# A change to a kernel

A Trainium2 kernel in raw Bass for eight cores. Each change is traced through the code before it is run; then its result is given, and at the end why.

## The inputs

From the reference program:

~~~python
D_MODEL = 1024
BATCH = 8
SEQ = 8192
DEPTH = 1
DEC_BATCH = 16
DEC_SEQ = 32
CHUNK = 64
D_MIX = D_MODEL
D_POOL = D_MIX // 2
D_HG = D_MIX - D_POOL
POOL_WINDOWS = (2, 4, 8, 16)
N_POOL_GROUPS = len(POOL_WINDOWS)
POOL_GROUP = D_POOL // N_POOL_GROUPS
POOL_HIST = max(POOL_WINDOWS) - 1
HG_HEAD_DIM = 128
HG_HEADS = D_HG // HG_HEAD_DIM
D_IN = D_POOL + 4 * D_HG
D_FF = -(-8 * D_MODEL // (3 * 256)) * 256
EPS = 1e-6
def setup_inputs(seed: int = 0) -> dict:
    key = jax.random.key(seed)
    ks = jax.random.split(key, 20)
    f32 = jnp.float32
    def nrm(k, shape, scale):
        return jax.random.normal(k, shape, f32) * scale
    return {
        "x_prompt": nrm(ks[0], (BATCH, SEQ, D_MODEL), 1.0),
        "x_sample": nrm(ks[1], (DEC_BATCH, DEC_SEQ, D_MODEL), 1.0),
        "cache_pool": nrm(ks[2], (DEPTH, DEC_BATCH, POOL_HIST, D_POOL), 1.0),
        "state_hgrn": nrm(ks[3], (DEPTH, DEC_BATCH, HG_HEADS, HG_HEAD_DIM, HG_HEAD_DIM), 0.5),
        "g_pre_mix": 1.0 + nrm(ks[4], (DEPTH, D_MODEL), 0.05),
        "w_in": nrm(ks[5], (DEPTH, D_MODEL, D_IN), D_MODEL ** -0.5),
        "w_pool": nrm(ks[6], (DEPTH, N_POOL_GROUPS, POOL_GROUP, POOL_GROUP), POOL_GROUP ** -0.5),
        "pool_scale": 1.0 + nrm(ks[7], (DEPTH, D_POOL), 0.05),
        "lb_logits": nrm(ks[8], (DEPTH + 1, D_HG), 0.5),
        "g_hg_norm": 1.0 + nrm(ks[9], (DEPTH, HG_HEAD_DIM), 0.05),
        "w_out": nrm(ks[10], (DEPTH, D_MIX, D_MODEL), D_MIX ** -0.5),
        "g_post_mix": 1.0 + nrm(ks[11], (DEPTH, D_MODEL), 0.05),
        "g_pre_ffn": 1.0 + nrm(ks[12], (DEPTH, D_MODEL), 0.05),
        "w_gate": nrm(ks[13], (DEPTH, D_MODEL, D_FF), D_MODEL ** -0.5),
        "w_up": nrm(ks[14], (DEPTH, D_MODEL, D_FF), D_MODEL ** -0.5),
        "w_down": nrm(ks[15], (DEPTH, D_FF, D_MODEL), D_FF ** -0.5),
        "g_post_ffn": 1.0 + nrm(ks[16], (DEPTH, D_MODEL), 0.05),
    }
~~~

## The kernel

This version passes the check below. Parts that the changes do not touch are left out, as marked.

~~~python
from contextlib import ExitStack
import numpy as np
import concourse.bass as bass
import concourse.mybir as mybir
from concourse.bass_utils import run_bass_kernel_spmd
F32 = mybir.dt.float32
BF16 = mybir.dt.bfloat16
AF = mybir.ActivationFunctionType
ALU = mybir.AluOpType
D = 1024
DIN = 2560
DFF = 2816
NFC = DFF // 128
SEQ = 8192
TT = 512
NT_FULL = SEQ // TT
CH = 32
EPS = 1e-6
NSLOT = 4
# ... lines 20 to 22 left out
RD = float(D) ** 0.5
RH = float(128) ** 0.5
# ... lines 25 to 29 left out
    maskneg = np.where((s // CH == t // CH) & (s <= t), -1.0, 0.0).astype(np.float32)
    band = np.zeros((128, 4, 128), np.float32)
    band0 = np.zeros((128, 4, 128), np.float32)
    bandp = np.zeros((128, 4, 16), np.float32)
# ... lines 34 to 39 left out
    bands_s = np.zeros((64, 2, 4, 64), np.float32)
# ... lines 41 to 50 left out
def ns(t):
    return 1 if t == 0 else 4
def pt(t):
    return 64 if t == 0 else 128
def tk(t):
# ... lines 56 to 61 stand in the diff
def w_units(t, b):
    if b in ("q", "f"):
        return [("W", t, b, i) for i in range(4)]
# ... lines 65 to 78 stand in the diff
    cast = [("N1C", t, j) for j in range(ns(t))]
    tr = [("N1T", t, j) for j in range(ns(t))]
# ... lines 81 to 85 left out
    return out
# ... lines 87 to 93 stand in the diff
        side.setdefault(int(first + k * step), []).extend(it)
def merge(main, side):
    out = []
    for k, it in enumerate(main):
        out.append(it)
        out += side.get(k, [])
    for k in sorted(side):
        if k >= len(main):
# ... lines 102 to 174 stand in the diff
    for fc in range(NFC):
# ... lines 176 to 179 left out
    side = {}
    t1, t2 = p + 1, p + 2
# ... lines 182 to 194 left out
    if t2 <= NT:
        side.setdefault(2, []).append(("XL", t2))
# ... lines 197 to 205 stand in the diff
    t1, t2 = p + 1, p + 2
    main = []
    side = {}
# ... lines 209 to 216 stand in the diff
            side.setdefault(2 * j + 5, []).append(("N2S", t1, j))
            side.setdefault(2 * j + 7, []).append(("N2C", t1, j))
# ... lines 219 to 221 left out
    for k, (nh, b) in enumerate(((0, 0), (0, 1), (0, 2), (1, 0), (1, 1), (1, 2))):
# ... lines 223 to 230 left out
        for j in range(4):
# ... lines 232 to 236 left out
            if b == 2 and nh == 1:
# ... lines 238 to 244 stand in the diff
    return merge(main, side)
# ... lines 246 to 250 left out
    if it[0] in ("G", "U"):
# ... lines 252 to 255 left out
def place_blocks(items):
    num, keys, begin, end = {}, [], [], []
    for i, it in enumerate(items):
# ... lines 259 to 267 left out
    ins = {}
    for n, (key, rep) in enumerate(keys):
        free = end[n - NSLOT] + 1 if n >= NSLOT else 0
        assert free <= begin[n], (n, key, free, begin[n])
        if 2 <= n < NSLOT:
# ... lines 273 to 280 stand in the diff
    out = []
    for i, it in enumerate(items):
# ... lines 283 to 297 left out
    def wait_ge(self, sem, val):
        if val > self.top.get(sem.name, 0):
            self.top[sem.name] = val
            self.h.wait_ge(sem, val)
def build_program(NT=NT_FULL):
# ... lines 303 to 310 left out
    def sb(name, shape, dt):
        return stack.enter_context(nc.sbuf_tensor(name, list(shape), dt))
# ... lines 313 to 318 left out
    gpre_d = din("g_pre_mix", [D])
    win_d = din("w_in", [D, DIN])
    wpool_d = din("w_pool", [4, 128, 128])
    pscale_d = din("pool_scale", [512])
    lbl_d = din("lb_logits", [2, 512])
    ghg_d = din("g_hg_norm", [128])
    wout_d = din("w_out", [D, D])
    gpm_d = din("g_post_mix", [D])
    gffn_d = din("g_pre_ffn", [D])
# ... lines 328 to 331 left out
    cid_d = din("c_ident", [128, 128])
    cmk_d = din("c_maskneg", [128, 128])
    cbd_d = din("c_band", [128, 512])
    cb0_d = din("c_band0", [128, 512])
    cbp_d = din("c_bandp", [128, 64])
    cbs_d = din("c_bands_s", [64, 512])
# ... lines 338 to 347 left out
    xb = [sb(f"xb{i}", [128, 4, D], F32) for i in range(3)]
# ... lines 349 to 351 left out
    actF_p = sb("actF", [128, 8, TT], BF16)
# ... lines 353 to 355 left out
    sgg_p = sb("sgg", [128, 4, 512], BF16)
    ufp = sb("ufp", [128, 512], F32)
# ... lines 358 to 364 stand in the diff
    dec_p = sb("dec", [128, 4, 16], F32)
    dec_s = sb("dec_s", [128, 4, 2], F32)
    attm = sb("attm", [128, 4, 128], BF16)
    yhg = sb("yhg", [128, 512], BF16)
    yT_p = sb("yT", [128, 8, TT], BF16)
    hT_p = sb("hT", [128, NFC, TT], BF16)
# ... lines 371 to 380 stand in the diff
    band = sb("band", [128, 4, 128], BF16)
    bandp = sb("bandp", [128, 4, 16], BF16)
# ... lines 383 to 386 left out
    gpre, gffn, pscale = cst[:, 0:8], cst[:, 8:16], cst[:, 16:20]
    lbt = cst[:, 20:28].rearrange("p (a h) -> p a h", a=2)
# ... lines 389 to 395 stand in the diff
    u_s, hist, v_s, sgg_s = hT_p[0:64, 7, :], hT_p[0:64, 8, :], hT_p[0:64, 9, :], hT_p[0:64, 10, :]
    qf_s = late(11, 1)[:, 0:256].rearrange("p (h n) -> p h n", h=4)
    nkT_s = late(11, 1)[:, 256:512].rearrange("p (h n) -> p h n", h=4)
    band0 = late(12, 1).rearrange("p (g d) -> p g d", g=4)
    bands_s = late(13, 1)[0:64, :].rearrange("p (a g n) -> p a g n", a=2, g=4)
# ... lines 401 to 406 stand in the diff
    for it in items:
        k = it[0] + it[2] if it[0] == "W" else it[0]
        count[k] = count.get(k, 0) + 1
# ... lines 410 to 416 stand in the diff
        bank_prev[key] = on_bank.get(b)
        on_bank[b] = key
    for it in items:
        k = it[0]
        if k == "W":
            put(rotation["W"] % 3 if it[1] < 2 else (4, 7)[rotation["W"] % 2], it)
            rotation["W"] += 1
        elif k in ("G", "U"):
# ... lines 425 to 442 stand in the diff
            put(0, it)
        elif k == "WF":
# ... lines 445 to 450 left out
    for it in items:
        if it[0] in ("N1C", "N2C"):
# ... lines 453 to 456 left out
        if it[0] in ("N1S", "N2S", "FQ", "OS", "DQ"):
            jk_prev[it] = on_jk
            on_jk = it
    gate_no = {}
    for it in items:
# ... lines 462 to 467 stand in the diff
            ends[num[block_of(it)]] = it
# ... lines 469 to 471 left out
    for it in items:
# ... lines 473 to 481 left out
    names = ["const_dve", "const_act", "const_pool", "wpt_full", "wpt_evac",
# ... lines 483 to 495 stand in the diff
    ld_ring = [sem(f"ld_ring{i}") for i in range(NSLOT)]
# ... lines 497 to 514 left out
    def v_of(t, j):
        return v_s if t == 0 else v_bf[:, j, :]
    def sgg_of(t, j):
        return sgg_s if t == 0 else sgg_p[:, j, :]
    def qf_of(t):
        return qf_s if t == 0 else qf_p[:, :, :]
# ... lines 521 to 524 left out
    def S_of(t, c):
        return S_s[c] if t == 0 else S32[:, :, :]
# ... lines 527 to 533 stand in the diff
        return bank(key).bitcast(BF16)
# ... lines 535 to 573 left out
    def scratch(key):
# ... lines 575 to 578 left out
        if key[0] == "wgu":
# ... lines 580 to 585 stand in the diff
        return 24 + 4 * (no("OS", t, j) % 2)
    def block_no(it):
        return num[block_of(it)]
    def tensor_program(h):
        q = Mono(h)
        def take(key):
            if bank_prev[key] is not None:
                s_, v_ = evac_of(bank_prev[key])
                q.wait_ge(s_, v_)
        def weights(it):
# ... lines 596 to 601 left out
            if key[0] == "wout":
                q.wait_ge(S["fold_evac"], 4 * no("WF", key[1]))
            return ring[n % NSLOT]
        q.wait_ge(S["const_dve"], 1)
# ... lines 606 to 620 stand in the diff
                P = pt(t)
                a = "n1" if k == "N1T" else "n2"
# ... lines 623 to 647 left out
            elif k == "E":
                t, j = it[1], it[2]
# ... lines 650 to 655 stand in the diff
                    for g in range(4):
# ... lines 657 to 681 left out
            elif k == "A":
                t, j = it[1], it[2]
# ... lines 684 to 690 stand in the diff
                    ins = h.matmul(bv[0:P, hd, 0:P], nkT_of(t)[:, hd, cols], qf_of(t)[:, hd, cols],
# ... lines 692 to 707 stand in the diff
                P = pt(t)
                q.wait_ge(S["a_evac"], no("A", t, j))
                q.wait_ge(S["wv_evac"], no("W", t, "v", j))
                take(it)
                bv = bank(it).rearrange("p (h v) -> p h v", h=4)
                for hd in range(4):
                    ins = h.matmul(bv[0:P, hd, :], attm[0:P, hd, 0:P], v_of(t, j)[0:P, hd * 128:(hd + 1) * 128],
# ... lines 715 to 732 stand in the diff
                P = pt(t)
                q.wait_ge(S["oy_done"], no("OY", t, j))
# ... lines 735 to 749 left out
                ins.then_inc(S["f_full"], 1)
            elif k in ("G", "U"):
                t, fc = it[1], it[2]
                T = tk(t)
                q.wait_ge(S["n2t_evac"], no("N2T", t, ns(t) - 1))
                sv = weights(it)[:].rearrange("p (a k n) -> p a k n", a=2, k=8)
                take(it)
                lo = (fc % 2) * 128
                for kc in range(8):
# ... lines 759 to 775 left out
    def scalar_program(h):
# ... lines 777 to 781 left out
        def free_xn(it):
            prev = xn_prev[it]
# ... lines 784 to 794 stand in the diff
                                       scale=pscale[:, g:g + 1])
# ... lines 796 to 818 left out
            elif k == "W":
                t, b, i = it[1], it[2], it[3]
                P, T = pt(t), tk(t)
                q.wait_ge(S[f"w{b}_full"], no(*it))
                if b == "q":
# ... lines 824 to 832 stand in the diff
                    if t == 0 or (t == NT and i == 3):
                        if t > 0:
                            q.wait_ge(S["st_misc"], 64)
                        h.activation(ufp[0:P, :], bank(it)[0:P, :], AF.Copy).then_inc(S["ufp_done"], 1)
                    h.activation(u_of(t, i)[0:P, :], bank(it)[0:P, :], AF.Copy).then_inc(S["wu_evac"], 1)
# ... lines 838 to 855 left out
            elif k == "SB":
                c = it[2]
                q.wait_ge(S["ld_sh"], 32)
                h.activation(Sbf[c][:, :, :], S_s[c], AF.Copy).then_inc(S["sb_bf"], 1)
            elif k == "S" and it[1] > 0:
# ... lines 861 to 876 stand in the diff
                    ins = h.activation(junk[0:P, hd * 128:(hd + 1) * 128], bv[0:P, hd, :], AF.Square,
# ... lines 878 to 916 left out
            elif k == "DQ":
# ... lines 918 to 923 left out
                h.activation(junk[0:P, 0:512], bank(key)[0:P, :], AF.Square, accum_out=stat_of(t)[0:P, col:col + 1]).then_inc(
# ... lines 925 to 949 stand in the diff
            elif k in ("N1T", "N2T"):
# ... lines 951 to 956 left out
                h.tensor_tensor(dst[:, :, j * 128:j * 128 + P],
                                bank16(it).rearrange("p (c t) -> p c t", t=128)[:, :, 0:P],
                                g8.unsqueeze(2).to_broadcast([128, 8, P]), ALU.mult).then_inc(S[a + "_evac"], 1)
# ... lines 960 to 968 stand in the diff
                h.tensor_scalar(f[:, 0:T], f[:, 0:T], lc1[:, hd:hd + 1], lc0[:, hd:hd + 1], ALU.mult, ALU.add).then_inc(
                    S["ga_f"], 1)
                q.wait_ge(S["ga_f"], gn + 1)
                if gn > 0:
# ... lines 973 to 991 stand in the diff
            elif k == "A":
# ... lines 993 to 1006 stand in the diff
                elif chunk(t, j, c) > 0:
                    q.wait_ge(S["s_mul"], no(*it) - 1)
                    q.wait_ge(S["s_bf"], chunk(t, j, c))
                cg = 4 * j + c
                h.tensor_tensor(Sx, Sx, bank(("P", t, j, c)).rearrange("p (h v) -> p h v", h=4), ALU.subtract).then_inc(
# ... lines 1012 to 1058 left out
            elif k == "DQ":
# ... lines 1060 to 1063 left out
                if nh == 0:
# ... lines 1065 to 1067 left out
                    else:
                        q.wait_ge(S["f_x"], no("FR", min(t + 1, NT), 3))
                        if t >= 2:
                            q.wait_ge(S["d_x"], no("DX", t - 1, j))
                        dst = fb[:, j, :]
                    h.tensor_tensor(dst[0:P, :], bank(key)[0:P, :], gpf_bc[0:P, 0:512], ALU.mult).then_inc(
                        S["d_evac"], 1)
# ... lines 1075 to 1080 stand in the diff
                        S["d_evac"], 1)
# ... lines 1082 to 1091 left out
    def gpsimd_program(h):
# ... lines 1093 to 1098 left out
        h.memset(hist32, 0.0).then_inc(S["hist_zero"], 1)
        h.memset(mhalf, -0.5)
# ... lines 1101 to 1111 stand in the diff
                sv = ring[s][:]
# ... lines 1113 to 1128 left out
                elif key[0] == "wdn":
                    nh, b = key[1]
                    nf = nfc_of(b)
                    h.dma_start(out=sv[:, 0:nf * 512].rearrange("p (k n) -> p k n", k=nf),
                                in_=wd_d[b * 1024:b * 1024 + nf * 128, nh * 512:(nh + 1) * 512].rearrange(
# ... lines 1134 to 1142 stand in the diff
            elif k == "N1R":
                t = it[1]
                q.wait_ge(S["n1_sq"], no("N1S", t, ns(t) - 1))
# ... lines 1146 to 1154 left out
            elif k == "OS":
# ... lines 1156 to 1169 stand in the diff
                q.wait_ge(S["d_ss"], no(*it))
                h.tensor_tensor(stat_of(t)[0:P, 60 + j:61 + j], stat_of(t)[0:P, 56 + j:57 + j], mhalf[0:P, 0:1], ALU.pow).then_inc(
                    S["d_rstd"], 1)
                q.wait_ge(S["d_x"], no(*it))
                if t == 0:
                    h.dma_start(out=ys_d, in_=xs_sb[:, :]).then_inc(S["st_ys"], 16)
                else:
                    r0 = (t - 1) * TT + j * 128
                    h.dma_start(out=y_d[r0:r0 + 128, :], in_=x_of(t, j)).then_inc(st_y[t % 3][j], 16)
# ... lines 1179 to 1184 stand in the diff
            h.dma_start(out=dst, in_=src, allow_slow_non_contiguous=True).then_inc(S["ld_const"], 16)
        q.wait_ge(S["hist_zero"], 1)
        for c in range(2):
            h.dma_start(out=hist32[32 * c + 17:32 * c + 32, :], in_=cpool_d[c]).then_inc(S["ld_cpool"], 16)
# ... lines 1189 to 1191 left out
        for it in items:
# ... lines 1193 to 1213 left out
            elif k == "XL":
# ... lines 1215 to 1222 stand in the diff
            elif k == "SO":
                c = it[2]
                q.wait_ge(S["s_mul"], no("S", 0, 0, c))
                h.dma_start(out=nhs_d[c].rearrange("h k v -> k h v"), in_=S_s[c]).then_inc(S["st_misc"], 16)
# ... lines 1227 to 1237 left out
        q.wait_ge(S["st_misc"], 96)
        q.wait_ge(S["st_ys"], 16)
        for t in range(max(NT - 2, 1), NT + 1):
            for j in range(4):
# ... lines 1242 to 1253 stand in the diff
        def _(h):
# ... lines 1255 to 1276 left out
    consts = make_consts()
# ... lines 1278 to 1303 left out
~~~

## The check

Each version is built for the chip and then run in the instruction-level simulator with its race detector on. The run must end, and the outputs must be finite and agree with the reference within bounds. A version can fail by a data race, a semaphore race, a deadlock, NaN or inf, wrong values, a read of memory that it has not written, or a refusal by the build. The simulator fills memory that was never written with NaN and refuses most reads of bytes that still belong to an earlier tile.

## Change 1, to the kernel above

~~~diff
--- before.py
+++ after.py
@@ -56,6 +56,8 @@
     return 64 if t == 0 else TT
 def ncj(t):
     return pt(t) // CH
+def pair_of(t, k):
+    return range(2 * k, 2 * k + 2)
 def nfc_of(b):
     return 8 if b < 2 else 6
 WB = {"u": 0, "q": 1, "f": 2, "v": 3, "g": 4}
@@ -65,14 +67,10 @@
     return [("W", t, b, j) for j in range(ns(t))]
 def sub_pieces(t, j):
     if t == 0:
-        return [[("A", 0, 0), ("P", 0, 0, 0), ("P", 0, 0, 1)], [("S", 0, 0, 0), ("S", 0, 0, 1), ("O", 0, 0)],
-                [("Q", 0, 0, 0), ("Q", 0, 0, 1), ("OS", 0, 0)]]
-    out = [[("A", t, j), ("P", t, j, 0)], [("P", t, j, 1), ("S", t, j, 0)], [("O", t, j), ("Q", t, j, 0)],
-           [("P", t, j, 2), ("S", t, j, 1)], [("Q", t, j, 1)], [("P", t, j, 3), ("S", t, j, 2)],
-           [("Q", t, j, 2)], [("S", t, j, 3)], [("Q", t, j, 3), ("OS", t, j)]]
-    if t == 1 and j == 0:
-        out[2] = [("O", t, j)]
-    return out
+        return [[("A", 0, 0), ("P", 0, 0, 0)], [("S", 0, 0, 0), ("S", 0, 0, 1), ("O", 0, 0)],
+                [("Q", 0, 0), ("OS", 0, 0)]]
+    return [[("A", t, j), ("P", t, j, 0)], [("S", t, j, 0)], [], [("S", t, j, 1), ("P", t, j, 1)], [],
+            [("S", t, j, 2), ("O", t, j)], [], [("Q", t, j), ("S", t, j, 3)], [("OS", t, j)]]
 def norm1(t):
     out = [[("N1S", t, j)] for j in range(ns(t))]
     out += [[("N1R", t)]]
@@ -87,7 +85,7 @@
 def gates(t):
     out = []
     for h in range(4):
-        out += [[("GA", t, h)], [("GB", t, h)]]
+        out += [[("GA", t, h), ("GM", t, h)], [("GB", t, h)]]
     return out
 def spread(side, items, first, step):
     for k, it in enumerate(items):
@@ -102,73 +100,88 @@
             out += side[k]
     return out
 def mix2(t):
-    out = []
-    for j in range(ns(t)):
-        out.append([("E", t, j)])
-    for j in range(ns(t)):
-        out.append([("NK", t, j)])
+    out = [[("NK", t, 0)]]
     for j in range(ns(t)):
         pieces = sub_pieces(t, j)
         if j > 0:
             pieces[2] = pieces[2] + [("OY", t, j - 1)]
             pieces[4] = pieces[4] + [("TL", t, j - 1)]
+        if j + 1 < ns(t):
+            pieces[6] = pieces[6] + [("NK", t, j + 1)]
+        pieces[7] = pieces[7] + [("E", t, j)]
         out += pieces
+    out += [[], [], [("OY", t, ns(t) - 1)], [], [("TL", t, ns(t) - 1)]]
     return out
 def plan_start():
-    out = [("WPT",), ("N1S", 0, 0), ("N1R", 0), ("N1C", 0, 0), ("N1T", 0, 0)]
+    out = [("N1S", 0, 0), ("N1R", 0), ("N1C", 0, 0), ("N1T", 0, 0)]
     for grp in norm1(1):
         out += grp
-    out += w_units(0, "q") + w_units(1, "q")
+    out += [("LB",), ("WPT",)]
     for i in range(4):
         out += [("W", 0, "f", i), ("GA", 0, i), ("GB", 0, i)]
     for i in range(4):
         out += [("W", 1, "f", i), ("GA", 1, i), ("GB", 1, i)]
+    for t in (0, 1):
+        for i in range(4):
+            out += [("W", t, "q", i), ("GM", t, i)]
     out += w_units(0, "v") + w_units(1, "v")
-    out += [("NK", 0, 0), ("SB", 0, 0), ("SB", 0, 1)]
-    subs0 = sub_pieces(0, 0)
+    out += [("SB", 0, 0), ("SB", 0, 1), ("NK", 0, 0), ("NK", 1, 0)]
+    sub_s = sub_pieces(0, 0)
     subs = [sub_pieces(1, j) for j in range(4)]
     wg = w_units(0, "g") + w_units(1, "g")
     wu = w_units(0, "u") + w_units(1, "u")
-    for grp in subs0:
-        out += grp
-    out += [("SO", 0, 0), ("SO", 0, 1)]
-    out += [("NK", 1, j) for j in range(4)]
+    out += sub_s[0] + sub_s[1]
     for k, grp in enumerate(subs[0]):
         out += grp
+        if k == 0:
+            out += sub_s[2]
+        if k == 3:
+            out += [("SO", 0, 0), ("SO", 0, 1), ("OY", 0, 0)]
+        if k == 4:
+            out += [("TL", 0, 0)]
         if k < 5:
             out.append(wg[k])
-    out += [("OY", 0, 0), ("TL", 0, 0)]
+        if k == 6:
+            out.append(("NK", 1, 1))
     for k, grp in enumerate(subs[1]):
         out += grp
-        if k == 1:
+        if k == 2:
             out.append(("OY", 1, 0))
-        if k == 3:
+        if k == 4:
             out.append(("TL", 1, 0))
         if k < 5:
             out.append(wu[k])
-    out += [("UO", 0), ("E", 0, 0)]
+        if k == 6:
+            out.append(("NK", 1, 2))
+    out += [("UO", 0), ("HI",), ("E", 0, 0)]
     for k, grp in enumerate(subs[2]):
         out += grp
-        if k == 1:
+        if k == 2:
             out.append(("OY", 1, 1))
-        if k == 3:
+        if k == 4:
             out.append(("TL", 1, 1))
-        if k < 4:
-            out.append(("E", 1, k))
+        if k == 6:
+            out.append(("NK", 1, 3))
+        if k == 8:
+            out.append(("WF", 0))
+        if k in (1, 3, 5, 7):
+            out.append(("E", 1, k // 2))
     out += [("GAIN",)]
     for k, grp in enumerate(subs[3]):
         out += grp
-        if k == 1:
+        if k == 2:
             out.append(("OY", 1, 2))
-        if k == 3:
+        if k == 4:
             out.append(("TL", 1, 2))
+        if k == 6:
+            out.append(("WF", 1))
     out += [("F", 0, 0, 0), ("F", 0, 0, 1), ("FQ", 0, 0), ("OY", 1, 3), ("FR", 0, 0)]
-    out += [("F", 1, 0, 0), ("F", 1, 0, 1), ("FQ", 1, 0), ("N2S", 0, 0), ("TL", 1, 3)]
-    out += [("F", 1, 1, 0), ("F", 1, 1, 1), ("FQ", 1, 1), ("N2C", 0, 0), ("FR", 1, 0)]
-    out += [("F", 1, 2, 0), ("F", 1, 2, 1), ("FQ", 1, 2), ("N2T", 0, 0), ("N2S", 1, 0), ("FR", 1, 1)]
-    out += [("F", 1, 3, 0), ("F", 1, 3, 1), ("FQ", 1, 3), ("N2S", 1, 1), ("N2C", 1, 0), ("FR", 1, 2), ("N2T", 1, 0),
-            ("N2C", 1, 1), ("N2S", 1, 2), ("FR", 1, 3), ("N2T", 1, 1), ("N2C", 1, 2), ("N2S", 1, 3), ("N2T", 1, 2),
-            ("N2C", 1, 3), ("N2T", 1, 3)]
+    out += [("F", 1, 1, 0), ("F", 1, 1, 1), ("FQ", 1, 1), ("N2S", 0, 0), ("TL", 1, 3)]
+    out += [("F", 1, 0, 0), ("F", 1, 0, 1), ("FQ", 1, 0), ("N2C", 0, 0), ("FR", 1, 1)]
+    out += [("F", 1, 3, 0), ("F", 1, 3, 1), ("FQ", 1, 3), ("N2T", 0, 0), ("N2S", 1, 1), ("FR", 1, 0)]
+    out += [("F", 1, 2, 0), ("F", 1, 2, 1), ("FQ", 1, 2), ("N2S", 1, 0), ("N2C", 1, 1), ("FR", 1, 3), ("N2T", 1, 1),
+            ("N2C", 1, 0), ("N2S", 1, 3), ("FR", 1, 2), ("N2T", 1, 0), ("N2C", 1, 3), ("N2S", 1, 2), ("N2T", 1, 3),
+            ("N2C", 1, 2), ("N2T", 1, 2)]
     return out
 def plan_a(p, NT):
     main = []
@@ -197,9 +210,9 @@
         for j in range(4):
             side.setdefault((18 + 2 * j) * per, []).append(("N1S", t2, j))
         side.setdefault(25 * per, []).append(("N1R", t2))
-        for k, hs in enumerate((28, 29, 34, 38)):
+        for k, hs in enumerate((26, 28, 33, 36)):
             side.setdefault(hs * per, []).append(("N1C", t2, k))
-        for k, hs in enumerate((32, 37, 40, 42)):
+        for k, hs in enumerate((30, 34, 37, 43)):
             side.setdefault(hs * per, []).append(("N1T", t2, k))
     return merge(main, side)
 def plan_b(p, NT):
@@ -209,8 +222,6 @@
     if t1 <= NT:
         for j in range(4):
             main += [("F", t1, j, 0), ("F", t1, j, 1)]
-        side.setdefault(0, []).append(("OY", t1, 3))
-        side.setdefault(4, []).append(("TL", t1, 3))
         for j in range(4):
             side.setdefault(2 * j + 1, []).append(("FQ", t1, j))
             side.setdefault(2 * j + 3, []).append(("FR", t1, j))
@@ -238,7 +249,7 @@
                 side.setdefault(len(main) - 1, []).append(("DX", p, j))
             if wb == "f":
                 at = len(main) - 1 + 2 * j
-                side.setdefault(at, []).append(("GA", t2, j))
+                side.setdefault(at, []).extend([("GA", t2, j), ("GM", t2, j)])
                 side.setdefault(at + 2, []).append(("GB", t2, j))
     if withw and t2 == NT:
         side.setdefault(len(main), []).append(("UO", t2))
@@ -273,8 +284,6 @@
             free = items.index(("N1R", 1)) + 1
         if rep == 1:
             ins.setdefault(free, []).append(("LC", n))
-            if key[0] == "wout":
-                ins.setdefault(free, []).append(("WF", key[1]))
             ins.setdefault(begin[n], []).append(("ST", n))
         else:
             ins.setdefault(free, []).append(("LR", n))
@@ -358,7 +367,6 @@
     th = [sb(f"th{i}", [128, TT], F32) for i in range(3)]
     tR = sb("tR", [128, TT], F32)
     tE1 = sb("tE1", [128, TT], F32)
-    tE2 = sb("tE2", [128, TT], F32)
     qf_p = sb("qf", [128, 4, TT], BF16)
     nkT_p = sb("nkT", [128, 4, TT], BF16)
     nk = sb("nk", [128, 4, 512], BF16)
@@ -371,10 +379,11 @@
     hT_s = sb("hT_s", [128, NFC, 64], BF16)
     sgate = [sb(f"sgate{i}", [128, TT], BF16) for i in range(2)]
     S32 = sb("S32", [128, 4, 128], F32)
-    Sbf = [sb(f"Sbf{i}", [128, 4, 128], BF16) for i in range(2)]
+    Sbf = [sb(f"Sbf{i}", [128, 4, 128], BF16) for i in range(4)]
     ring = [sb(f"ring{i}", [128, 4096], BF16) for i in range(NSLOT)]
     fb = sb("fb", [128, 4, 512], F32)
     fb1 = sb("fb1", [128, 512], F32)
+    tE2 = fb1
     junk = sb("junk", [128, D], BF16)
     ident = sb("ident", [128, 128], BF16)
     maskneg = sb("maskneg", [128, 128], F32)
@@ -389,7 +398,7 @@
     lbv, lc0, lc1, ghg, mhalf = cst[:, 28:32], cst[:, 32:36], cst[:, 36:40], cst[:, 40:41], cst[:, 41:45]
     def late(chunk, n):
         return hT_p[:, chunk:chunk + n, :].rearrange("p a n -> p (a n)")
-    tmpw = hT_p[:, 0:4, :]
+    tmpw = [hT_p[:, 0:4, :], fb[:, 0:2, :].bitcast(BF16)]
     wpT = late(4, 1).rearrange("p (g d) -> p g d", g=4)
     wpool = late(5, 1).rearrange("p (g d) -> p g d", g=4)
     actT_s = late(6, 1).rearrange("p (k n) -> p k n", k=8)
@@ -401,6 +410,7 @@
     S_s = [late(14 + 2 * c, 2).bitcast(F32).rearrange("p (h n) -> p h n", h=4) for c in range(2)]
     hist32 = late(18, 2).bitcast(F32)[0:64, :]
     stc = xb[2]
+    cE_s = late(20, 2).bitcast(F32)
     psum = stack.enter_context(nc.psum_tensor("psum", [128, 8, 512], F32))
     items, num, blocks = place_blocks(plan(NT))
     count, where = {}, {}
@@ -410,7 +420,7 @@
         where[it] = count[k]
     def no(*it):
         return where[it]
-    rotation = {"F": 0, "W": 0, "GU": 0, "P": 0, "O": 0}
+    rotation = {"W": 0, "GU": 0, "P": 0}
     bank_of, bank_prev, on_bank = {}, {}, {}
     def put(b, key):
         bank_of[key] = b
@@ -425,18 +435,17 @@
             put(rotation["GU"] % 3, it)
             rotation["GU"] += 1
         elif k == "O":
-            put(3 + rotation["O"] % 2, it)
-            rotation["O"] += 1
+            put(3, it)
         elif k == "P":
-            put(6 + rotation["P"] % 2, it)
-            rotation["P"] += 1
+            for c in pair_of(it[1], it[3]):
+                put((4, 6, 7)[rotation["P"] % 3], (k, it[1], it[2], c))
+                rotation["P"] += 1
         elif k in ("A", "E", "NK", "TL", "N1T"):
             put(5, it)
         elif k == "N2T":
             put(5 if it[1] == 2 else 5 + it[2] % 2, it)
         elif k == "F":
-            put(2 * (rotation["F"] % 2) + it[3], it)
-            rotation["F"] += it[3]
+            put(2 * (it[2] % 2) + it[3], it)
         elif k == "D" and it[3] == 0:
             put(6 if it[1] == 0 else it[4], (k, it[1], it[2], it[4]))
         elif k == "WPT":
@@ -462,6 +471,12 @@
         if it[0] == "GA":
             gate_no[it[1:]] = len(gate_no)
     gate_key = {v: k for k, v in gate_no.items()}
+    gb_before, dx_before = {}, {}
+    ngb = ndx = 0
+    for it in items:
+        gb_before[it], dx_before[it] = ngb, ndx
+        ngb += it[0] == "GB"
+        ndx += it[0] == "DX"
     ends = {}
     for it in items:
         if block_of(it) is not None:
@@ -483,13 +498,13 @@
              "n1_sq", "n1_e", "n1_rstd", "n1_xn", "n1t_full", "n1t_evac",
              "n2_sq", "n2_e", "n2_rstd", "n2_xn", "n2t_full", "n2t_evac",
              "wq_full", "wq_evac", "wf_full", "wf_evac", "wv_full", "wv_evac", "wu_full", "wu_evac",
-             "wg_full", "wg_evac", "ga_f", "ga_r", "ga_scan", "gb_rec", "gb_nk", "gq_mul", "gq_dec",
+             "wg_full", "wg_evac", "ga_f", "ga_r", "ga_scan", "gb_rec", "gb_nk", "gq_mul", "gq_dec", "lb_done", "hist_ld",
              "e_full", "e_evac", "nk_full", "nk_evac", "a_full", "a_evac", "p_full", "o_full", "q_full",
              "s_sub", "s_mul", "s_bf", "sb_bf", "os_sq", "os_e", "os_rstd", "oy_done", "tl_full", "tl_evac",
              "f_full", "f_sq", "f_evac", "f_e", "f_rstd", "f_x", "g_full", "g_evac", "u_full", "u_hm",
              "d_full", "d_sq", "d_evac", "d_ss", "d_rstd", "d_x",
              "fold_full", "fold_evac", "ld_fold", "ufp_done", "hist_zero", "hist_done", "gain",
-             "ld_const", "ld_gain", "ld_xs", "ld_cpool", "ld_sh", "st_misc", "st_ys"]
+             "ld_ident", "ld_const", "ld_gain", "ld_xs", "ld_cpool", "ld_sh", "st_misc", "st_ys"]
     S = {n: sem(n) for n in names}
     ld_x = [[sem(f"ld_x{i}_{j}") for j in range(4)] for i in range(3)]
     st_y = [[sem(f"st_y{i}_{j}") for j in range(4)] for i in range(3)]
@@ -527,7 +542,7 @@
     def chunk(t, j, c):
         return 16 * (t - 1) + 4 * j + c
     def sb_of(t, j, c):
-        return Sbf[c] if t == 0 else Sbf[(chunk(t, j, c) - 1) % 2]
+        return Sbf[c] if t == 0 else Sbf[(chunk(t, j, c) - 1) % 4]
     def bank(key):
         return psum[:, bank_of[key], :]
     def bank16(key):
@@ -580,6 +595,18 @@
             return wgu_s[key[1]].rearrange("p a k n -> p (a k n)"), 4096
         nh, b = key[1]
         return wdn_s[nh, b, :, 0:nfc_of(b), :].rearrange("p k n -> p (k n)"), nfc_of(b) * 512
+    def f_of(t, hd):
+        if t == 0:
+            return cE_s[:, 256 + hd * 64:320 + hd * 64]
+        if t == 1:
+            return xb[0][:, 2 + hd // 2, (hd % 2) * 512:(hd % 2) * 512 + 512]
+        return th[gate_no[(t, hd)] % 3][:, :]
+    def E1_of(t, hd):
+        if t == 0:
+            return cE_s[:, hd * 64:hd * 64 + 64]
+        if t == 1:
+            return xb[0][:, hd // 2, (hd % 2) * 512:(hd % 2) * 512 + 512]
+        return tE1[:, :]
     def stat_of(t):
         return stat[:, 80:160] if t == 0 else stat[:, 0:80]
     def os_at(t, j):
@@ -606,15 +633,17 @@
         for it in items:
             k = it[0]
             if k == "WPT":
+                q.wait_ge(S["const_dve"], 2)
                 for g in range(4):
                     ins = h.transpose(bank16(it)[:, g * 128:(g + 1) * 128], wpool[:, g, :], ident[:, :])
                 ins.then_inc(S["wpt_full"], 1)
             elif k == "WF":
                 q.wait_ge(S["wpt_evac"], 1)
-                q.wait_ge(S["ld_fold"], 16 * no("WF", it[1]))
+                q.wait_ge(S["ld_fold"], 32)
+                wp_x = tmpw[it[1]].rearrange("p a (b n) -> p (a b) n", n=512)
                 for g in range(4):
                     take(("WF", it[1], g))
-                    h.matmul(bank(("WF", it[1], g)), wpT[:, g, :], tmpw[:, g, :], start=True, stop=True).then_inc(
+                    h.matmul(bank(("WF", it[1], g)), wpT[:, g, :], wp_x[:, g, :], start=True, stop=True).then_inc(
                         S["fold_full"], 1)
             elif k in ("N1T", "N2T"):
                 t, j = it[1], it[2]
@@ -650,6 +679,7 @@
                 q.wait_ge(S["wu_evac"], no("W", t, "u", j))
                 if t == 0:
                     q.wait_ge(S["hist_done"], 1)
+                q.wait_ge(S["const_dve"], 3)
                 take(it)
                 if t == 0:
                     bv = bank(it)[:, 0:256].rearrange("p (g t) -> p g t", g=4)
@@ -684,7 +714,7 @@
                 P = pt(t)
                 cols = slice(j * 128, j * 128 + P)
                 q.wait_ge(S["gb_nk"], no("GB", t, 3))
-                q.wait_ge(S["gq_mul"], no("GA", t, 3))
+                q.wait_ge(S["gq_mul"], no("GM", t, 3))
                 take(it)
                 bv = bank(it).rearrange("p (h t) -> p h t", h=4)
                 for hd in range(4):
@@ -692,16 +722,17 @@
                                    start=True, stop=True, skip_group_check=True)
                 ins.then_inc(S["a_full"], 1)
             elif k == "P":
-                t, j, c = it[1:]
-                rows = slice(c * CH, (c + 1) * CH)
+                t, j, half = it[1:]
                 q.wait_ge(S["nk_evac"], no("NK", t, j))
                 q.wait_ge(S["wv_evac"], no("W", t, "v", j))
-                take(it)
-                bv = bank(it).rearrange("p (h v) -> p h v", h=4)
+                for c in pair_of(t, half):
+                    take(("P", t, j, c))
                 for hd in range(4):
                     hc = slice(hd * 128, (hd + 1) * 128)
-                    ins = h.matmul(bv[:, hd, :], nk[rows, j, hc], v_of(t, j)[rows, hc], start=True, stop=True,
-                                   skip_group_check=True, tile_position=(c * CH, 0))
+                    for c in pair_of(t, half):
+                        rows = slice(c * CH, (c + 1) * CH)
+                        ins = h.matmul(bank(("P", t, j, c))[:, hc], nk[rows, j, hc], v_of(t, j)[rows, hc],
+                                       start=True, stop=True, skip_group_check=True, tile_position=(c * CH, 0))
                 ins.then_inc(S["p_full"], 1)
             elif k == "O":
                 t, j = it[1], it[2]
@@ -715,18 +746,19 @@
                                    start=(hd == 0), stop=False, skip_group_check=True)
                 ins.then_inc(S["o_full"], 1)
             elif k == "Q":
-                t, j, c = it[1:]
+                t, j = it[1], it[2]
                 if t == 0:
-                    q.wait_ge(S["sb_bf"], no("SB", 0, c))
+                    q.wait_ge(S["sb_bf"], 2)
                 else:
-                    g = chunk(t, j, c) - 1
-                    q.wait_ge(S["s_bf"], g + 1)
+                    q.wait_ge(S["s_bf"], chunk(t, j, 3))
                 bv = bank(("O", t, j)).rearrange("p (h v) -> p h v", h=4)
-                tok = j * 128 + c * CH
+                live = [c for c in range(ncj(t)) if t == 0 or chunk(t, j, c) > 0]
                 for hd in range(4):
-                    ins = h.matmul(bv[c * CH:(c + 1) * CH, hd, :], qf_of(t)[:, hd, tok:tok + CH],
-                                   sb_of(t, j, c)[:, hd, :], start=False, stop=(c == ncj(t) - 1),
-                                   skip_group_check=True, tile_position=(0, c * CH))
+                    for c in live:
+                        tok = j * 128 + c * CH
+                        ins = h.matmul(bv[c * CH:(c + 1) * CH, hd, :], qf_of(t)[:, hd, tok:tok + CH],
+                                       sb_of(t, j, c)[:, hd, :], start=False, stop=True,
+                                       skip_group_check=True, tile_position=(0, c * CH))
                 ins.then_inc(S["q_full"], 1)
             elif k == "TL":
                 t, j = it[1], it[2]
@@ -784,11 +816,12 @@
             if prev is not None:
                 a = "n1t_full" if prev[0] == "N1C" else "n2t_full"
                 q.wait_ge(S[a], no(prev[0][0:2] + "T", prev[1], prev[2]))
-        q.wait_ge(S["const_dve"], 1)
-        h.activation(lbv, lbv, AF.Tanh, scale=0.5).then_inc(S["const_act"], 1)
         for it in items:
             k = it[0]
-            if k == "WPT":
+            if k == "LB":
+                q.wait_ge(S["const_dve"], 2)
+                h.activation(lbv, lbv, AF.Tanh, scale=0.5).then_inc(S["const_act"], 1)
+            elif k == "WPT":
                 q.wait_ge(S["wpt_full"], 1)
                 for g in range(4):
                     ins = h.activation(wpT[:, g, :], bank16(it)[:, g * 128:(g + 1) * 128], AF.Copy,
@@ -824,9 +857,9 @@
                     h.activation(qf_of(t)[:, i, 0:T], bank(it)[:, 0:T], AF.Silu).then_inc(S["wq_evac"], 1)
                 elif b == "f":
                     gn = gate_no[(t, i)]
-                    if gn >= 3:
+                    if gn >= 11:
                         q.wait_ge(S["gb_nk"], no("GB", *gate_key[gn - 3]))
-                    h.activation(th[gn % 3][:, 0:T], bank(it)[:, 0:T], AF.Tanh, scale=0.5).then_inc(S["wf_evac"], 1)
+                    h.activation(f_of(t, i)[:, 0:T], bank(it)[:, 0:T], AF.Tanh, scale=0.5).then_inc(S["wf_evac"], 1)
                 elif b == "v":
                     h.activation(v_of(t, i)[0:P, :], bank(it)[0:P, :], AF.Copy).then_inc(S["wv_evac"], 1)
                 elif b == "u":
@@ -861,16 +894,15 @@
                 t, j, c = it[1:]
                 g = chunk(t, j, c)
                 q.wait_ge(S["s_mul"], no(*it))
-                if g < 2:
-                    q.wait_ge(S["q_full"], no("Q", 0, 0, g))
+                if g < 3:
+                    q.wait_ge(S["q_full"], no("Q", 0, 0))
                 else:
-                    pc = chunk(t, j, c) - 1
-                    q.wait_ge(S["q_full"], no("Q", 1 + pc // 16, pc % 16 // 4, pc % 4))
-                h.activation(Sbf[g % 2][:, :, :], S32[:, :, :], AF.Copy).then_inc(S["s_bf"], 1)
+                    q.wait_ge(S["q_full"], no("Q", 1 + (g - 3) // 16, (g - 3) % 16 // 4))
+                h.activation(Sbf[g % 4][:, :, :], S32[:, :, :], AF.Copy).then_inc(S["s_bf"], 1)
             elif k == "OS":
                 t, j = it[1], it[2]
                 P = pt(t)
-                q.wait_ge(S["q_full"], no("Q", t, j, ncj(t) - 1))
+                q.wait_ge(S["q_full"], no("Q", t, j))
                 free_junk(it)
                 bv = bank(("O", t, j)).rearrange("p (h v) -> p h v", h=4)
                 for hd in range(4):
@@ -925,25 +957,29 @@
                     S["d_sq"], 1)
     def vector_program(h):
         q = Mono(h)
-        q.wait_ge(S["ld_const"], 16 * NCONST)
+        q.wait_ge(S["ld_ident"], 32)
         h.tensor_copy(ident[:, :], stc[:, 0, 0:128])
-        h.tensor_copy(wpool.rearrange("p g d -> p (g d)"), stc[:, 0, 512:1024])
-        h.tensor_copy(band[:].rearrange("p g t -> p (g t)"), stc[:, 1, 0:512])
-        h.tensor_copy(band0.rearrange("p g t -> p (g t)"), stc[:, 1, 512:1024])
-        h.tensor_copy(bandp[:].rearrange("p g t -> p (g t)"), stc[:, 2, 0:64])
-        h.tensor_copy(bands_s.rearrange("p a g t -> p (a g t)"), stc[0:64, 2, 512:1024])
-        h.tensor_scalar(gpre, gpre, RD, None, ALU.mult)
-        h.tensor_scalar(gffn, gffn, RD, None, ALU.mult)
-        h.tensor_scalar(ghg, ghg, RH, None, ALU.mult)
-        h.tensor_tensor(lbv, lbt[:, 0, :], lbt[:, 1, :], ALU.subtract).then_inc(S["const_dve"], 1)
-        q.wait_ge(S["const_act"], 1)
+        h.tensor_scalar(gpre, gpre, RD, None, ALU.mult).then_inc(S["const_dve"], 1)
+        q.wait_ge(S["const_dve"], 1)
         q.wait_ge(S["const_pool"], 1)
-        h.tensor_scalar(lc1, lbv, -0.25, 0.25, ALU.mult, ALU.add)
-        h.tensor_scalar(lc0, lbv, 0.25, 0.75, ALU.mult, ALU.add).then_inc(S["const_dve"], 1)
-        q.wait_ge(S["const_dve"], 2)
         for it in items:
             k = it[0]
-            if k == "GAIN":
+            if k == "LB":
+                q.wait_ge(S["ld_const"], 16 * NCONST)
+                h.tensor_copy(wpool.rearrange("p g d -> p (g d)"), stc[:, 0, 512:1024])
+                h.tensor_scalar(gffn, gffn, RD, None, ALU.mult)
+                h.tensor_scalar(ghg, ghg, RH, None, ALU.mult)
+                h.tensor_tensor(lbv, lbt[:, 0, :], lbt[:, 1, :], ALU.subtract).then_inc(S["const_dve"], 1)
+                h.tensor_copy(band[:].rearrange("p g t -> p (g t)"), stc[:, 1, 0:512])
+                h.tensor_copy(band0.rearrange("p g t -> p (g t)"), stc[:, 1, 512:1024])
+                h.tensor_copy(bandp[:].rearrange("p g t -> p (g t)"), stc[:, 2, 0:64])
+                h.tensor_copy(bands_s.rearrange("p a g t -> p (a g t)"), stc[0:64, 2, 512:1024]).then_inc(
+                    S["const_dve"], 1)
+                q.wait_ge(S["const_act"], 1)
+                h.tensor_scalar(lc1, lbv, -0.25, 0.25, ALU.mult, ALU.add)
+                h.tensor_scalar(lc0, lbv, 0.25, 0.75, ALU.mult, ALU.add).then_inc(S["lb_done"], 1)
+                q.wait_ge(S["lb_done"], 1)
+            elif k == "GAIN":
                 q.wait_ge(S["ld_gain"], 32)
                 h.tensor_scalar(gpm_bc[:, :], gpm_bc[:, :], RD, None, ALU.mult)
                 h.tensor_scalar(gpf_bc[:, :], gpf_bc[:, :], RD, None, ALU.mult).then_inc(S["gain"], 1)
@@ -960,9 +996,8 @@
             elif k == "GA":
                 t, hd = it[1], it[2]
                 T = tk(t)
-                n = T // CH
                 gn = gate_no[(t, hd)]
-                f = th[gn % 3]
+                f, E1 = f_of(t, hd), E1_of(t, hd)
                 r3 = tR[:, 0:T].rearrange("p (c t) -> p c t", t=CH)
                 f3 = f[:, 0:T].rearrange("p (c t) -> p c t", t=CH)
                 q.wait_ge(S["wf_evac"], no("W", t, "f", hd))
@@ -973,19 +1008,21 @@
                     q.wait_ge(S["ga_scan"], gn)
                 h.tensor_copy(r3[:, :, 0:1], f3[:, :, 0:1]).then_inc(S["ga_r"], 1)
                 q.wait_ge(S["ga_r"], gn + 1)
-                if gn > 0:
+                if t >= 2:
                     q.wait_ge(S["gq_dec"], gn)
                     q.wait_ge(S["gb_rec"], gn)
-                h.tensor_tensor_scan(tE1[:, 0:T], f[:, 0:T], tR[:, 0:T], 0.0, ALU.mult, ALU.max).then_inc(S["ga_scan"], 1)
+                h.tensor_tensor_scan(E1[:, 0:T], f[:, 0:T], tR[:, 0:T], 0.0, ALU.mult, ALU.max).then_inc(S["ga_scan"], 1)
             elif k == "GB":
                 t, hd = it[1], it[2]
                 T = tk(t)
                 gn = gate_no[(t, hd)]
-                f = th[gn % 3]
+                f, E1 = f_of(t, hd), E1_of(t, hd)
                 q.wait_ge(S["ga_scan"], gn + 1)
                 if gn > 0:
                     q.wait_ge(S["gb_nk"], gn)
-                h.reciprocal(tE2[:, 0:T], tE1[:, 0:T]).then_inc(S["gb_rec"], 1)
+                if dx_before[it] > 0:
+                    q.wait_ge(S["d_x"], dx_before[it])
+                h.reciprocal(tE2[:, 0:T], E1[:, 0:T]).then_inc(S["gb_rec"], 1)
                 q.wait_ge(S["gb_rec"], gn + 1)
                 h.scalar_tensor_tensor(nkT_of(t)[:, hd, 0:T], f[:, 0:T], 1.0, tE2[:, 0:T], ALU.subtract,
                                        ALU.mult).then_inc(S["gb_nk"], 1)
@@ -993,14 +1030,16 @@
                 t, j = it[1], it[2]
                 P = pt(t)
                 q.wait_ge(S["a_full"], no(*it))
+                if no(*it) > 1:
+                    q.wait_ge(S["o_full"], no(*it) - 1)
                 h.tensor_tensor(attm[0:P, :, 0:P], bank(it).rearrange("p (h t) -> p h t", h=4)[0:P, :, 0:P],
                                 maskneg[0:P, 0:P].unsqueeze(1).to_broadcast([P, 4, P]), ALU.mult).then_inc(
                                     S["a_evac"], 1)
             elif k == "S":
                 t, j, c = it[1:]
                 Sx = S_of(t, c)
-                q.wait_ge(S["p_full"], no("P", t, j, c))
-                q.wait_ge(S["gq_dec"], no("GA", t, 3))
+                q.wait_ge(S["p_full"], no("P", t, j, c // 2))
+                q.wait_ge(S["gq_dec"], no("GM", t, 3))
                 if t == 0:
                     q.wait_ge(S["ld_sh"], 32)
                     q.wait_ge(S["sb_bf"], no("SB", 0, c))
@@ -1075,6 +1114,7 @@
                 else:
                     h.tensor_scalar(stat_of(t)[0:P, 56 + j:57 + j], stat_of(t)[0:P, 48 + 2 * j:49 + 2 * j],
                                     stat_of(t)[0:P, 49 + 2 * j:50 + 2 * j], DEPS, ALU.add, ALU.add).then_inc(S["d_ss"], 1)
+                    q.wait_ge(S["gb_nk"], gb_before[it])
                     if no("DX", t, j) > 1:
                         q.wait_ge(S["d_x"], no("DX", t, j) - 1)
                     h.tensor_tensor(fb1[0:P, :], bank(key)[0:P, :], gpf_bc[0:P, 512:1024], ALU.mult).then_inc(
@@ -1101,11 +1141,12 @@
         h.memset(tR[:, :], 0.0)
         h.memset(S32[:, :, :], 0.0).then_inc(S["const_pool"], 1)
         q.wait_ge(S["const_pool"], 1)
-        q.wait_ge(S["ld_cpool"], 32)
-        h.tensor_copy(hist, hist32).then_inc(S["hist_done"], 1)
         for it in items:
             k = it[0]
-            if k == "LC":
+            if k == "HI":
+                q.wait_ge(S["ld_cpool"], 32)
+                h.tensor_copy(hist, hist32).then_inc(S["hist_done"], 1)
+            elif k == "LC":
                 n = it[1]
                 key = blocks[n][0]
                 s = n % NSLOT
@@ -1134,9 +1175,7 @@
                                     "(k p) n -> p k n", p=128)).then_inc(ld_cast[s], 16)
                 else:
                     cols = slice(key[1] * 512, (key[1] + 1) * 512)
-                    if key[1] == 1:
-                        q.wait_ge(S["fold_full"], 4)
-                    h.dma_start(out=tmpw, in_=wout_d[0:512, cols].rearrange("(k p) n -> p k n", p=128)).then_inc(
+                    h.dma_start(out=tmpw[key[1]].rearrange("p a (b n) -> p (a b) n", n=512), in_=wout_d[0:512, cols].rearrange("(k p) n -> p k n", p=128)).then_inc(
                         S["ld_fold"], 16)
                     h.dma_start(out=sv.rearrange("p (k n) -> p k n", k=8)[:, 4:8, :],
                                 in_=wout_d[512:1024, cols].rearrange("(k p) n -> p k n", p=128)).then_inc(ld_cast[s], 16)
@@ -1156,14 +1195,15 @@
                 t, j = it[1], it[2]
                 q.wait_ge(S["os_sq"], no(*it))
                 rstd(t, os_at(t, j), 40 + os_at(t, j), 48 + os_at(t, j), 4, HEPS, S["os_e"], no(*it), S["os_rstd"])
-            elif k == "GA":
+            elif k == "GM":
                 t, hd = it[1], it[2]
                 T = tk(t)
-                q.wait_ge(S["ga_scan"], no(*it))
+                E1 = E1_of(t, hd)
+                q.wait_ge(S["ga_scan"], no("GA", t, hd))
                 q.wait_ge(S["wq_evac"], no("W", t, "q", hd))
-                h.tensor_tensor(qf_of(t)[:, hd, 0:T], qf_of(t)[:, hd, 0:T], tE1[:, 0:T], ALU.mult).then_inc(S["gq_mul"], 1)
+                h.tensor_tensor(qf_of(t)[:, hd, 0:T], qf_of(t)[:, hd, 0:T], E1[:, 0:T], ALU.mult).then_inc(S["gq_mul"], 1)
                 h.tensor_copy(dec_of(t)[:, hd, 0:T // CH],
-                              tE1[:, 0:T].rearrange("p (c t) -> p c t", t=CH)[:, :, CH - 1]).then_inc(S["gq_dec"], 1)
+                              E1[:, 0:T].rearrange("p (c t) -> p c t", t=CH)[:, :, CH - 1]).then_inc(S["gq_dec"], 1)
             elif k == "DX":
                 t, j = it[1], it[2]
                 P = pt(t)
@@ -1179,6 +1219,9 @@
     def sync_program(h):
         q = Mono(h)
         h.dma_start(out=xs_sb[:, :], in_=xs_d).then_inc(S["ld_xs"], 16)
+        h.dma_start(out=stc[:, 0, 0:128], in_=cid_d).then_inc(S["ld_ident"], 16)
+        h.dma_start(out=gpre, in_=gpre_d.rearrange("(k p) -> p k", p=128), allow_slow_non_contiguous=True).then_inc(
+            S["ld_ident"], 16)
         for j in range(4):
             h.dma_start(out=x_of(1, j), in_=x_d[j * 128:(j + 1) * 128, :]).then_inc(ld_x[1][j], 16)
         for dst, src in consts:
@@ -1215,8 +1258,11 @@
                 t = it[1]
                 for j in range(4):
                     if t == 2:
-                        q.wait_ge(S["const_dve"], 1)
-                    elif t > 3:
+                        q.wait_ge(S["const_dve"], 3)
+                    elif t == 3:
+                        q.wait_ge(S["gq_dec"], no("GM", 1, 3))
+                        q.wait_ge(S["gb_nk"], no("GB", 1, 3))
+                    else:
                         q.wait_ge(st_y[t % 3][j], 16 * x_turn(t - 3))
                     r0 = (t - 1) * TT + j * 128
                     h.dma_start(out=x_of(t, j), in_=x_d[r0:r0 + 128, :]).then_inc(ld_x[t % 3][j], 16)
@@ -1242,12 +1288,11 @@
                 q.wait_ge(st_y[t % 3][j], 16 * x_turn(t))
         for s in range(NSLOT):
             q.wait_ge(st_ring[s], 16 * store_cnt[s])
-    consts = [(stc[:, 0, 0:128], cid_d), (maskneg[:, :], cmk_d), (stc[:, 1, 0:512], cbd_d),
-              (stc[:, 1, 512:1024], cb0_d), (stc[:, 2, 0:64], cbp_d), (stc[0:64, 2, 512:1024], cbs_d),
+    consts = [(gffn, gffn_d.rearrange("(k p) -> p k", p=128)), (lbt, lbl_d.rearrange("r (h p) -> p r h", p=128)),
+              (pscale, pscale_d.rearrange("(g p) -> p g", p=128)), (ghg, ghg_d.rearrange("(p a) -> p a", a=1)),
               (stc[:, 0, 512:1024].rearrange("p (g d) -> p g d", g=4), wpool_d.rearrange("g c d -> c g d")),
-              (gpre, gpre_d.rearrange("(k p) -> p k", p=128)), (gffn, gffn_d.rearrange("(k p) -> p k", p=128)),
-              (pscale, pscale_d.rearrange("(g p) -> p g", p=128)), (lbt, lbl_d.rearrange("r (h p) -> p r h", p=128)),
-              (ghg, ghg_d.rearrange("(p a) -> p a", a=1))]
+              (maskneg[:, :], cmk_d), (stc[:, 1, 0:512], cbd_d), (stc[:, 1, 512:1024], cb0_d),
+              (stc[:, 2, 0:64], cbp_d), (stc[0:64, 2, 512:1024], cbs_d)]
     NCONST = len(consts)
     with nc.Block() as block:
         @block.tensor
~~~

### Trace

1. The diff, hunk by hunk.
- `pair_of`, `sub_pieces`: P becomes pairs, two per sub-tile for t >= 1 and one for t=0; Q becomes one item.
- `gates`, `mix2`, `plan_start`: GM split from GA; LB, HI and WF become plan items; OY(t,3) and TL(t,3) move into `mix2`; tile 1's F, FQ, FR and N2* run in sub-tile order 1, 0, 3, 2.
- `plan_a`, `plan_b`, `place_blocks`: N1C/N1T times move, GM is added, WF insertion is dropped.
- Buffers: `tE2 = fb1`, four `Sbf`, two `tmpw`, `cE_s` in `hT_p` chunks 20-21, gate scratch for t=1 in `xb[0]`.
- Banks: O on 3, P on (4,6,7), F by the parity of j.
- Semaphores: `lb_done`, `hist_ld`, `ld_ident`; `const_dve` reaches 3.
- Engine programs: among others, waits in WPT, WF, E, A, P, Q, S, GA, GB, GM, DQ and XL; the order of the constant loads.

2. P pair. Can its two row tiles collide in PSUM? `put((4, 6, 7)[rotation["P"] % 3], ...)` gives consecutive chunks different banks: first pair 4,6, next 7,4, then 6,7. The Trainium skill's PSUM page makes two row tiles in one bank an error; here the banks differ. The second pair reuses the bank of c=0, and S(t,j,0) precedes it in the plan, so `take` can be met. S waits `no("P", t, j, c // 2)`, and `ins` is the last matmul of the pair. Matmuls finish in program order, so one increment covers both. Closed.

3. Four `Sbf`. Chunk g writes `Sbf[g % 4]`; Q reads `(chunk - 1) % 4`. Q(1,0) waits `s_bf` >= 3, skips chunk 0, and reads slots 0,1,2 from S 0..2. S chunk 3 writes slot 3 after Q(1,0), the Q that holds chunk 0. S chunk 4 overwrites slot 0, last read by chunk 1 in Q(1,0): (4-3)//4 = 0. Middle, g=20: it waits Q for chunk 17, Q(2,0), the reader of slot 0. Chunks 0..2 wait Q(0,0), and Q(0,0) is planned before S(1,0,0). Closed with no cycle.

4. O on bank 3 alone. O(1,0) is in piece 5, and OY(0,0) comes at k=3; O(1,1) follows OY(1,0) at k=2. In `mix2`, OY(t,j-1) is in piece 2 and O(t,j) in piece 5. `start=(hd == 0)` clears the bank once, and the Q matmuls add with start=False. F(1,1,1) takes bank 3 after OY(1,3) in the plan. Closed.

5. Gates. GM for t=0,1 runs late, but each head has its own E1. `cE_s` has 512 fp32 columns: E1 at 0..255, f at 256..511. For t=1 the `xb[0]` rows 0-1 hold E1 and rows 2-3 hold f; XL(3) waits `gq_dec` and `gb_nk` for tile 1. For t=2, gn=8 starts on `th[2]`; from gn=11 the wait on gn-3 protects reuse. `gq_dec` >= gn counts GMs in plan order: 8 before GA(2,0). Closed.

6. `tE2 = fb1`. GB waits `d_x` for the earlier DX items, and DQ waits `gb_nk` for the earlier GBs. Whether each DX directly follows its DQ rests partly on left-out lines of `plan_b`; nothing printed contradicts it.

7. Constants. `const_dve` rises at gpre, at lbv and at bands_s. WPT waits 2, after the `wpool` copy; E and XL(2) wait 3. `ident` and gpre arrive on `ld_ident`, two DMAs, waited at 32. LB waits all of `NCONST`. Closed.

8. WF. The plan puts WF(0) in the third sub-tile of tile 1, while wout is blocks 5 and 6, whose slots free at the ends of blocks 1 and 2, well before. So `ld_fold` >= 32 can be met. `tmpw[1]` in `fb` is 2×512 fp32, which is 4×512 bf16, read before any F. Closed.

9. The permuted order of tile 1. Which waits assume that sub-tile 3 is last? N2T order in the plan is (0,0), (1,1), (1,0), (1,3), (1,2), so `no` gives 1, 2, 3, 4, 5. Vector evacuates in that order, each raising `n2t_evac` by 1. The unchanged G/U line is `q.wait_ge(S["n2t_evac"], no("N2T", t, ns(t) - 1))`. For t=1 that is `no("N2T", 1, 3)` = 4. The fifth evacuation, N2T(1,2), writes `dst[:, :, 256:384]` and is not covered. Before the change the order was 0,1,2,3 and the wait was 5.

10. Does another edge close it? N2T(1,2) is on bank 5, and its `take` looks back to N2T(1,0), value 3. The first G and U items use banks 0, 1, 2, whose previous holders are F(1,2,0), F(1,2,1) and F(1,3,0). Those evacuations precede N2T(1,2) on Vector, because FR(1,2) is planned before it, so they give no later edge. `weights(it)` concerns the ring. The transpose itself precedes G on TensorE, but the Vector multiply that follows it does not. If U(0,0) precedes G(1,0), its own Vector evacuation is an edge for a later user of its bank; within the first three G/U items no bank is reused. The exact interleaving of tiles 0 and 1 in `plan_a` is left out; with one fc of tile 0 then tile 1, G(1,0) is among those three. G(1,0) then streams all 512 columns of the activations for each kc, while columns 256..383 may be in the middle of being written. Engines run independently unless a semaphore joins them, as the Trainium skill's architecture page states.

11. The same order touches `no("FR", min(t + 1, NT), 3)` in DQ: for t=1 this points to tile 2, which runs in plain order, so with NT above 1 it is complete. The `dst` used when t=0 is left out.

12. Weighing. The P banks, the Sbf rotation and the gate scratch close. The N2T count does not: 4 is waited for and 5 is needed. The read has no order against Vector's write, and the race detector would report it independently of timing. Wrong values could follow, but the unordered pair is met first. The forecast is a data race on the normalised activations of tile 1.

Verdict before the run: it fails with a data race (chance of passing: 9 in 100).

### Result

The version read memory that it had not written, or went out of bounds.

~~~text
RuntimeError: Attempt to read data for sbuf tensor actF (id: 13) accessed memory that's partially uninitialized
~~~

## Trying a fix

Steps 9 and 10 found this fault: G and U for tile 1 wait for an `n2t_evac` count of 4 instead of 5, so columns 256..383 of `actF` can be unwritten. A maximum over the sub-tiles supplies 5. The `f_x` wait gets the same treatment.

~~~diff
--- before.py
+++ after.py
@@ -784,5 +784,5 @@
                 t, fc = it[1], it[2]
                 T = tk(t)
-                q.wait_ge(S["n2t_evac"], no("N2T", t, ns(t) - 1))
+                q.wait_ge(S["n2t_evac"], max(no("N2T", t, i) for i in range(ns(t))))
                 sv = weights(it)[:].rearrange("p (a k n) -> p a k n", a=2, k=8)
                 take(it)
@@ -1106,5 +1106,5 @@
                         dst = ufp
                     else:
-                        q.wait_ge(S["f_x"], no("FR", min(t + 1, NT), 3))
+                        q.wait_ge(S["f_x"], max(no("FR", min(t + 1, NT), i) for i in range(4)))
                         if t >= 2:
                             q.wait_ge(S["d_x"], no("DX", t - 1, j))
~~~

Every N2T of tile 1 precedes the first G in the plan, so a count of 5 is reachable and covers all 512 columns before any read. Later tiles keep their values, and tile 0 still waits for 1. The wider `f_x` wait changes a value only when NT is 1. The remaining risk is a left-out line that also takes sub-tile 3 as last, or another hazard of this large change that the first error hid, such as reuse of `fb1`. Chance of passing: 77 in 100.

The patched version gave wrong values.

~~~text
output 0 (8, 8192, 1024): relative error 5.218e-03 (under 2e-2 is asked for); farthest at (5, 8159, 925): -3.0008301734924316 for -3.0565104484558105
output 1 (16, 32, 1024): relative error 5.213e-03 (under 2e-2 is asked for); farthest at (1, 15, 29): -1.1469886302947998 for -1.196245551109314
output 2 (1, 8, 15, 512): relative error 2.870e-03 (under 2e-2 is asked for); farthest at (0, 0, 2, 204): 0.6791573762893677 for 0.6658892631530762
output 3 (1, 8, 4, 128, 128): relative error 3.949e-03 (under 2e-2 is asked for); farthest at (0, 3, 1, 99, 69): 1.680616855621338 for 1.6923860311508179
output 4 (1, 16, 15, 512): relative error 2.884e-03 (under 2e-2 is asked for); farthest at (0, 5, 12, 455): 2.3782804012298584 for 2.3919568061828613
output 5 (1, 16, 4, 128, 128): relative error 2.697e+01 (under 2e-2 is asked for); farthest at (0, 3, 3, 127, 31): -1679.20751953125 for -0.7393350005149841
~~~

### A second try, on top of the first

The first try cured the uninitialized read; the next run shows a second fault that it hid. Only output 5, the sample state, is wrong: relative error 2.697e+01. It alone depends on P for tile 0. In `plan_start`, `("NK", 1, 0)` now stands before `sub_s[0]`. Both NK items fill slot 0 of `nk`, which P reads as `nk[rows, j, hc]` for both tiles. A(0,0) shares bank 5 with NK(1,0), so `take` likely waits for that evacuation before A and P run. P(0,0,0) then multiplies tile 1's keys by tile 0's values, always in that order, so no race appears. Outputs 0 and 1 do not need this product. The repair has to keep tile 0's keys until P(0,0,0) has read them, so NK(1,0) moves directly behind `sub_s[0]`.

~~~diff
--- before.py
+++ after.py
@@ -126,10 +126,10 @@
             out += [("W", t, "q", i), ("GM", t, i)]
     out += w_units(0, "v") + w_units(1, "v")
-    out += [("SB", 0, 0), ("SB", 0, 1), ("NK", 0, 0), ("NK", 1, 0)]
+    out += [("SB", 0, 0), ("SB", 0, 1), ("NK", 0, 0)]
     sub_s = sub_pieces(0, 0)
     subs = [sub_pieces(1, j) for j in range(4)]
     wg = w_units(0, "g") + w_units(1, "g")
     wu = w_units(0, "u") + w_units(1, "u")
-    out += sub_s[0] + sub_s[1]
+    out += sub_s[0] + [("NK", 1, 0)] + sub_s[1]
     for k, grp in enumerate(subs[0]):
         out += grp
~~~

TensorE now issues P(0,0,0) before the NK(1,0) transposes, and its matmuls finish in order, so an evacuation that waits for those transposes cannot overwrite `nk` early. Bank 5 passes from NK(0,0) to A(0,0), NK(1,0) and A(1,0), each after an evacuation that nothing later holds up. NK counts and P banks stay the same. The other five outputs already agree. The risk left is a wait in the left-out NK evacuation lines. Chance of passing: 93 in 100.

The patched version passed the check.

The run confirms the two-line move of `("NK", 1, 0)`: all outputs now agree, in the simulator only, since the patched version was not run on a chip. Together the patches cure both faults and give up only NK(1,0)'s place ahead of tile 0's A and P. The second cause rests in part on left-out lines: `evac_of`, and the NK evacuation, whose write to slot 0 of `nk` for both tiles is inferred from P's printed read `nk[rows, j, hc]`. The `f_x` edit was never tested alone, and "only when NT is 1" assumes that left-out lines keep t=0 from it.

## Why change 1 failed

The deciding rule comes from the code: a count proves completion only up to the item whose ordinal it equals. In the passing kernel the sub-tile order 0, 1, 2, 3 made the last index also the last ordinal. Tile 1 is the first full tile, so the columns left uncovered had no earlier contents. The first message does not name the instruction; that the reader is G(1,0) is likely.

The second rule concerns a shared slot. A count of at least the first fill is also satisfied after a second fill, so it says nothing of which contents the reader meets. A refill has to follow the last reader of the old contents. Before the change `plan_start` appended all of `subs0` before the first NK of tile 1, which protected that slot.

A chip could read the columns of the first fault too early: the Trainium skill's architecture page says engines synchronise only through semaphores.

The trace in hindsight. Step 9 reached the first cause with the right numbers. Step 12 went wrong in "the unordered pair is met first". It assumed that the missing edge would be reported as a race and did not ask what the bytes held. Step 10 says the columns "may be in the middle of being written"; before N2T(1,2) they had never been written, and the check refuses such a read.

One place went unvisited. Step 2 examined the banks of the P pair but not its operand `nk`, whose slot depends on j and not on t. It did not compare the places of NK(1,0) and P(0,0,0) in `plan_start`. The first error hid this second fault, which appeared as wrong values once the count was mended. The patched version carries both repairs; the move of NK(1,0) was not run without the count repair.

To carry over. When a change permutes sub-tiles, recheck every wait that uses the ordinal of the last index, and take the largest ordinal. Then ask whether the uncovered bytes were ever written before: if they were not, the check can stop at an uninitialised read where a race would be expected. When a change reorders a plan, also check for every shared slot that the last reader of the old contents stands before the next fill.
